# A change to a kernel

A Trainium2 kernel in Tile. Each change is traced through the code before it is run; then its result is given, and at the end why.

## The inputs

From the reference program:

~~~python
D_MODEL = 1024
BATCH = 1
SEQ = 512
DEPTH = 1
D_RNN = 1344
RNN_BLOCKS = 16
RNN_BLOCK_W = D_RNN // RNN_BLOCKS
RNN_CONV_W = 4
LRU_C = 8.0
N_HEADS = 16
N_KV = 4
HEAD_DIM = 64
GROUP = N_HEADS // N_KV
CMP_LEN = 32
CMP_STRIDE = 16
CMP_HIDDEN = 128
SEL_LEN = 64
N_SELECT = 16
WINDOW = 512
Q_BLOCK = 64
D_FF = 3 * D_MODEL
FFN_CONV_W = 3
EPS = 1e-6
NEG = -1e30
FORCE = 1e6
kernel_name = 'hybrid_rglru_nsa_convffn'
_drawn_inputs = setup_inputs
def setup_inputs(seed: int = 0) -> dict:
    key = jax.random.key(seed)
    k = jax.random.split(key, 28)
    def nrm(kk, shape, scale):
        return jax.random.normal(kk, shape, jnp.float32) * scale
    d, hd = D_MODEL, HEAD_DIM
    n_in = 2 * D_RNN + N_HEADS * hd + 6 * N_KV * hd + 3 * N_HEADS + 2 * d
    u = jax.random.uniform(k[9], (D_RNN,), jnp.float32, 0.9, 0.999)
    sg = u ** (1.0 / LRU_C)
    lam = jnp.log(sg) - jnp.log1p(-sg)
    return {
        'x': nrm(k[0], (BATCH, SEQ, d), 1.0),
        'norm1_g': 1.0 + nrm(k[1], (d,), 0.02),
        'w_in': nrm(k[2], (d, n_in), d ** -0.5),
        'rnn_conv_w': nrm(k[3], (RNN_CONV_W, D_RNN), RNN_CONV_W ** -0.5),
        'rnn_conv_b': nrm(k[4], (D_RNN,), 0.02),
        'rg_w_a': nrm(k[5], (RNN_BLOCKS, RNN_BLOCK_W, RNN_BLOCK_W), RNN_BLOCK_W ** -0.5),
        'rg_b_a': nrm(k[6], (D_RNN,), 0.02),
        'rg_w_x': nrm(k[7], (RNN_BLOCKS, RNN_BLOCK_W, RNN_BLOCK_W), RNN_BLOCK_W ** -0.5),
        'rg_b_x': nrm(k[8], (D_RNN,), 0.02),
        'lru_lambda': lam,
        'w_rnn_out': nrm(k[10], (D_RNN, d), D_RNN ** -0.5),
        'q_norm_g': 1.0 + nrm(k[11], (hd,), 0.02),
        'k_cmp_norm_g': 1.0 + nrm(k[12], (hd,), 0.02),
        'k_slc_norm_g': 1.0 + nrm(k[13], (hd,), 0.02),
        'k_win_norm_g': 1.0 + nrm(k[14], (hd,), 0.02),
        'cmp_pe_k': nrm(k[15], (CMP_LEN, hd), 0.1),
        'cmp_w1_k': nrm(k[16], (CMP_LEN * hd, CMP_HIDDEN), (CMP_LEN * hd) ** -0.5),
        'cmp_w2_k': nrm(k[17], (CMP_HIDDEN, hd), CMP_HIDDEN ** -0.5),
        'cmp_pe_v': nrm(k[18], (CMP_LEN, hd), 0.1),
        'cmp_w1_v': nrm(k[19], (CMP_LEN * hd, CMP_HIDDEN), (CMP_LEN * hd) ** -0.5),
        'cmp_w2_v': nrm(k[20], (CMP_HIDDEN, hd), CMP_HIDDEN ** -0.5),
        'w_attn_out': nrm(k[21], (N_HEADS * hd, d), (N_HEADS * hd) ** -0.5),
        'w_out': nrm(k[22], (d, d), d ** -0.5),
        'norm2_g': 1.0 + nrm(k[23], (d,), 0.02),
        'w_up': nrm(k[24], (d, 2 * D_FF), d ** -0.5),
        'ffn_conv_w': nrm(k[25], (FFN_CONV_W, 2 * D_FF), FFN_CONV_W ** -0.5),
        'ffn_conv_b': nrm(k[26], (2 * D_FF,), 0.02),
        'w_down': nrm(k[27], (D_FF, d), D_FF ** -0.5),
    }
def setup_inputs(seed=0):
    import zlib
    import numpy as np
    out = dict(_drawn_inputs(seed))
    spreads = {}
    factors = {'norm1_g': 6.662,
     'rg_b_a': 24.75,
     'rg_b_x': 8.0,
     'q_norm_g': 8.0,
     'k_cmp_norm_g': 50.155,
     'k_slc_norm_g': 8.0,
     'k_win_norm_g': 8.0,
     'cmp_pe_k': 8.0,
     'cmp_pe_v': 27.536,
     'norm2_g': 15.532,
     'ffn_conv_b': 15.375,
     'rnn_conv_b': 3.635}
    for name, (base, spread) in spreads.items():
        noise = np.random.default_rng([zlib.crc32(name.encode()), seed]).standard_normal(out[name].shape)
        drawn = base * np.exp(spread * noise) if base else spread * noise
        out[name] = jnp.asarray(drawn.astype(out[name].dtype))
    for name, factor in factors.items():
        out[name] = (out[name] * factor).astype(out[name].dtype)
    return out
~~~

## The kernel

This version passes the check below. Parts that the changes do not touch are left out, as marked.

~~~python
from contextlib import ExitStack, nullcontext
import numpy as np
import concourse.bass as bass
import concourse.tile as tile
from concourse import mybir
F32 = mybir.dt.float32
F32R = mybir.dt.float32r
I32 = mybir.dt.int32
AF = mybir.ActivationFunctionType
ALU = mybir.AluOpType
AX = mybir.AxisListType
PSUM = bass.MemoryType.PSUM
S = 512
D = 1024
D_RNN = 1344
D_FF = 3072
CH = 126
NCH = 11
NEG = -8e30
EPS = 1e-6
KO = D // 128
FC = D_FF // 128
# ... lines 23 to 35 left out
LAG = 2
STEPS = (1, 1, 2, 2, 0, 0)
CMP_AT, CSTEP = 3, 4
MS_L0, MS_L, KL1, KL2, QN_L = 4, 3, 12, 14, 6
MS1, RT1, SQ_W = 3, 9, 4
VP0 = 4
HPRI = 200
# ... lines 43 to 48 stand in the diff
RNN_STEPS = ("rx0 rx1 rx2 rx3 rg0 rx4 rx5 rg1 scan0 rgate0 rgate1 rg2 rgate2 rgate3 rx6 gelu0 rx7 rgate4 rgate5 rg3 "
             "scan1 rx8 rx9 rgate6 rx10 rgate7 gelu1 rgate8 rg4 rg5 scan2 rgate9 gelu2")
RNN_STEPS = [(s.rstrip("0123456789"), int(s.lstrip("abcdefghijklmnopqrstuvwxyz"))) for s in RNN_STEPS.split()]
MERGE = ("roa0 roa1 roa2 rob0 a0 a1 roa3 b0 b1 roa4 rob1 a2 b2 roa5 a3 b3 roa6 rob2 a4 b4 a5 b5 roa7 rob3 "
         "a6 b6 a7 b7").split()
def weight_plan():
    p = [("kc", 0, 1024), ("kc", 1, 1024), ("vc", 0, 1024), ("vc", 1, 1024)]
    p += [("ks", 0, 1024), ("kw", 0, 1024), ("w1k", 0, 1024), ("w1k", 1, 1024), ("q", 0, 1024)]
    p += [("w1v", 0, 1024), ("w1v", 1, 1024), ("q", 1, 1024), ("w2", 0, 192)]
    p += [("v0", 0, 912), ("v0", 1, 912), ("v0", 2, 608)]
    for k, c in FILLS:
        if k == "k":
            p += [("ks", c, 1024), ("kw", c, 1024)]
        elif k == "v":
            p += [("v1", 0, 1024), ("v1", 1, 1024)]
        elif k in ("q", "mga", "mgr"):
            p.append((k, c, 1024))
    p += [("ao", c, 1024) for c in range(8)]
    p += [(k, c, 256 if (k, c) == ("rg", 5) else 1024) for k, c in RNN_STEPS if k not in ("scan", "gelu")]
    for step in MERGE:
        p += [(step[:3], int(step[3:]), 1024)] if step[:2] == "ro" else []
    p += [("wo", c, 1024) for c in range(8)]
    for j in range(NPL):
        p += [("up", j, 1024), ("up", FC + j, 1024)]
# ... lines 73 to 79 stand in the diff
def drain(g):
    while True:
        try:
            next(g)
        except StopIteration as e:
            return e.value
def rows(c):
    return min(CH, D_RNN - CH * c)
class Kern:
    def __init__(self, tc, nc, a, out):
        self.tc, self.nc, self.a, self.out = tc, nc, a, out
        self.wpos = 0
        self.wpri = 0
        self.pool_lo = False
        self.wready = {}
        self.sum_steps = self.sums()
        self.sum_at = SUM_AT
        self.sum_done = NPL - 1
        self.rp2 = None
    def wtiles(self, rp=None, one=True):
        one = one and rp is not None
        raw = (rp or self.wp).tile([128, 1024], F32, name="wraw", bufs=1 if one else 2)
        hi = self.wp.tile([128, 1024], F32R, name="whi", bufs=3)
        lo = self.wp.tile([128, 1024], F32R, name="wlo", bufs=3)
        return raw, hi, lo
    def _wprep(self, i, rp=None, pri=None):
        nc = self.nc
        name, c, n = PLAN[i]
        more = self.rp2 if rp is None and i % 2 else None
# ... lines 109 to 114 stand in the diff
        if name in ("u1", "u2", "u3"):
            while self.sum_done < c:
                next(self.sum_steps)
            s = lambda n: self.ws[c][32 * n:32 * n + 32].rearrange("r (p x) -> (r p) x", p=4)
# ... lines 119 to 129 stand in the diff
        with self.tc.high_priority(self.wpri if pri is None else pri):
            self.last_hi = nc.scalar.copy(hi[:, :n], raw[:, :n])
            if self.pool_lo and (name, c) not in DVE_LO:
                for o in range(0, n, 256):
                    e = slice(o, min(o + 256, n))
                    nc.gpsimd.tensor_sub(lo[:, e], raw[:, e], hi[:, e].bitcast(F32))
            else:
                e = 512 if name == "rob" else n
                nc.vector.tensor_sub(lo[:, :e], raw[:, :e], hi[:, :e].bitcast(F32))
        if name == "rob":
            r = rows(NCH - 1)
            b = lambda x: x[:r, 512:].rearrange("p (m b c) -> p m b c", m=2, b=2)[:, :, 1]
            with self.tc.high_priority(HPRI):
                nc.vector.tensor_sub(b(hi), b(raw), b(hi).bitcast(F32))
        if name == "rg" and n == 1024:
            x = hi[:, 512:]
            with self.tc.high_priority(HPRI):
                nc.scalar.activation(x, x.bitcast(F32), AF.Copy, scale=self.cc[:, C_HL:C_HL + 1])
                nc.vector.scalar_tensor_tensor(x, lo[:, 512:].bitcast(F32), self.cc[:, C_HL + 1:C_HL + 2],
                                               x.bitcast(F32), ALU.mult, ALU.add)
        self.wready[(name, c)] = (hi, lo)
    def w(self, name, c, ahead=1):
        i = WIDX[(name, c)]
        while self.wpos <= min(i + ahead, len(PLAN) - 1):
            self._wprep(self.wpos)
            self.wpos += 1
        return self.wready.pop((name, c))
    def mm3(self, ps, wt, cols, rhs, first, last, rows=128):
        nc = self.nc
        wh, wl = (w[:rows, cols] for w in wt)
        xh, xl = (x[:rows] for x in rhs)
        nc.tensor.matmul(ps, wh, xh, start=first, stop=False)
        nc.tensor.matmul(ps, wh, xl, start=False, stop=False)
        nc.tensor.matmul(ps, wl, xh, start=False, stop=last)
    def proj_g(self, name, c):
        wt = self.w(name, c)
        ps = self.mmps()
        for k in range(KO):
            self.mm3(ps, wt, slice(128 * k, 128 * k + 128), (self.xh[:, k], self.xl[:, k]), k == 0, k == KO - 1)
            yield
        return ps
    def mmps(self):
        if self.early is None:
            return self.ps.tile([128, S], F32, name="mm", bufs=self.mmb)
        tag = EARLY[self.early]
        self.early += 1
        return self.ps.tile([128, S], F32, name="em", tag={"m": "mm", "S": "S"}[tag], bufs={"m": 2, "S": 3}[tag])
    def proj(self, name, c):
        return drain(self.proj_g(name, c))
    def split(self, hi, lo, src):
        self.nc.scalar.copy(hi, src)
        self.nc.vector.tensor_sub(lo, src, hi.bitcast(F32))
    def rsqrt(self, y, m, t):
        v = self.nc.vector
        v.tensor_scalar(y.bitcast(I32), m.bitcast(I32), -0.5, 1597463007.0, op0=ALU.mult, op1=ALU.add)
        v.tensor_mul(t, y, y)
        v.tensor_mul(t, t, m)
        v.scalar_tensor_tensor(t, t, -10.0 / 3, t, ALU.add, ALU.mult)
        v.scalar_tensor_tensor(y, t, 5.0, y, ALU.add, ALU.mult)
        v.tensor_mul(t, y, y)
        v.scalar_tensor_tensor(t, t, -0.5 * (3.0 / 8) ** 3, m, ALU.mult, ALU.mult)
        v.scalar_tensor_tensor(y, t, 1.5 * 3.0 / 8, y, ALU.add, ALU.mult)
    def norm_in(self, k, x, gcol):
# ... lines 193 to 195 left out
        return nc.vector.scalar_tensor_tensor(self.xl[:, k], x, g, self.xh[:, k].bitcast(F32), ALU.mult, ALU.subtract)
    def norm_sq(self, k, x, pool):
# ... lines 198 to 201 left out
        else:
            sq = pool.tile([128, S], F32, name="sq", bufs=2)
            nc.scalar.activation(sq, x, AF.Square)
            nc.gpsimd.tensor_tensor(self.sqa, self.sqa, sq, ALU.add)
    def build(self):
        tc, nc, a = self.tc, self.nc, self.a
        tp = lambda name, **kw: tc.tile_pool(name=name, bufs=1, reuse_waits="tile", **kw)
        L = ExitStack()
        with L:
            L.enter_context(tp("rpad", side="right")).tile([128, 56], F32, name="rpad")
            self.cst = L.enter_context(tp("cst"))
            self.wp = L.enter_context(tp("wp"))
            xp = self.xp = L.enter_context(tp("xp"))
            drp = self.drp = L.enter_context(tc.tile_pool(name="drp", bufs=1, space=bass.MemoryType.DRAM))
            self.mg = {}
            for n in ("mga", "mgr"):
                for c in range(8):
                    self.mg[n, c] = drp.tile([128, S], F32, name=f"{n}{c}")
# ... lines 220 to 228 left out
            R2 = ExitStack()
            with R2:
                with tp("at") as self.at, ExitStack() as at_ps, tc.manual_schedule(engines={mybir.EngineType.PE}):
                    self.ps = at_ps.enter_context(tp("psA", space=PSUM))
                    self.mmb = 2
                    self.early = 0
                    with tp("ea1", side="right") as self.ea:
                        pss = self.norm1()
                    with tp("ea2", side="right") as self.ea:
                        self.before_heads(pss)
                    self.early = None
                    otp = R2.enter_context(tp("otp", side="right"))
                    self.ot = otp.tile([128, KO, S], F32, name="ot")
                    self.mgo = at_ps.enter_context(tp("mgo"))
                    self.pool_lo = True
                    with tp("hd") as self.hd:
                        fills = self.heads()
                    otl = R2.enter_context(tp("otl", side="right"))
                    self.out_split(otl)
                    for _ in fills:
                        self.tick()
                    self.pool_lo = False
                mgp = L.enter_context(tp("mgp"))
                self.ma = mgp.tile([128, KO, S], F32, name="ma")
                PB = ExitStack()
                self.ps = PB.enter_context(tp("psB", space=PSUM))
                self.mmb = 7
                with tp("xr") as self.xr:
                    self.attn_out()
            with tp("hgp", side="right") as self.hgp:
                self.hgh, self.hgl = {}, {}
                self.wpri = HPRI
                with tp("rnn") as self.rn:
                    self.rnn()
                self.wpri = 0
                with tp("mrg") as self.mr:
# ... lines 265 to 267 left out
                    self.xn = mgp.tile([128, KO, S], F32, name="xn", tag="ma")
                    self.w_out()
            with tp("ff") as self.ff, tc.manual_schedule(engines={mybir.EngineType.PE}):
                self.ffn()
            PB.close()
    def run(self, g):
        while True:
# ... lines 275 to 279 left out
    def norm1(self):
        nc, a, at = self.nc, self.a, self.ea
# ... lines 282 to 290 left out
        c = [slice(n * j, n * j + n) for j in range(4)]
# ... lines 292 to 295 left out
        for _ in range(10):
            nc.tensor.matmul(msp, warm[:, 0:128], warm, start=True, stop=True)
        nc.vector.memset(self.ones.bitcast(F32), 1.0)
        pss = [self.mmps() for _ in range(2)]
        for j in range(4):
            for i in range(2):
                k = 2 * j + i
                raw, hi, lo = wt[i]
                self.split(hi[:, c[j]], lo[:, c[j]], raw[:, c[j]])
                xl = self.norm_in(k, x[:, k], P_G1)
                if i == 1:
                    for kk in (k - 1, k):
                        o = slice(128 * kk, 128 * kk + 128)
# ... lines 309 to 329 left out
        def token_rstd():
            ms = msp[:, 0:8].rearrange("p (t c) -> p t c", t=4)
# ... lines 332 to 353 left out
        nc, at = self.nc, self.at
# ... lines 355 to 361 left out
        self.pool_lo = True
# ... lines 363 to 371 left out
        for _ in range(VP0):
# ... lines 373 to 388 left out
        return self.ps.tile(shape, F32, name="sp", tag=tag, bufs=n)
    def heads(self):
# ... lines 391 to 400 left out
        for _ in range(6):
            next(S0, None)
            fill(1)
        cs = self.cmp_scores(0)
        drain(cs)
# ... lines 406 to 413 left out
        for h in range(16):
            nx = self.scores(h + 1) if h < 15 else iter(())
            at = self.attend(h, cur, mid)
            for step, ns in enumerate(STEPS):
# ... lines 418 to 420 left out
                if step == CMP_AT and h % 4 == 3 and h < 15:
                    cs = self.cmp_scores(h // 4 + 1)
# ... lines 423 to 426 left out
            if h < 15:
                cur = drain(nx)
# ... lines 429 to 453 left out
    def compress_in(self, kind, pss):
        nc, at = self.nc, self.ea
# ... lines 456 to 467 left out
        flat = lambda t: t.rearrange("p g m q -> p (g m q)")
# ... lines 469 to 478 left out
        nc, at = self.nc, self.ea
        ch = getattr(self, "ch" + kind)
        ps = self.mmps()[:, 0:272].rearrange("p (s g i) -> p s g i", s=2, g=4)
# ... lines 482 to 510 left out
    def compress_out(self):
        nc, at, keep = self.nc, self.ea, self.at
        w2h, w2l = self.w("w2", 0)
        hk, (hv, hvl) = self.hk, self.hv
        ps = self.mmps()[:, 0:256].rearrange("p (g d) -> p g d", g=4)
# ... lines 516 to 524 left out
        ps = self.mmps()[:, 0:128]
        self.mm3(ps, (w2h, w2l), slice(0, 128), (hk[:, 0], hk[:, 1]), True, True)
        kc = at.tile([128, 128], F32, name="kcn")
        k2 = at.tile([128, 128], F32, name="kc2")
# ... lines 529 to 533 left out
        def rest():
            ms = self.ps.tile([128, 128], F32, name="T", bufs=2)
# ... lines 536 to 542 left out
    def head_ms(self, ps, dst):
        nc, at = self.nc, self.at
# ... lines 545 to 547 left out
        def rest():
            ms = self.short_ps([128, 4, 2])
# ... lines 550 to 555 left out
        nc, at = self.nc, self.at
# ... lines 557 to 563 left out
    def k_pair(self, p):
        nc, at = self.nc, self.at
        raws = []
        msb = at.tile([128, 4, 4], F32, name="kms", bufs=2)
        for x, name in enumerate(("ks", "kw")):
            ps = yield from self.proj_g(name, p)
            raw = at.tile([128, S], F32, name="kraw", bufs=2)
# ... lines 571 to 592 left out
    def k_fin(self, g, x):
        nc, at = self.nc, self.at
# ... lines 595 to 597 left out
        raw = self.kraw[g // 2][x]
# ... lines 599 to 606 left out
        nc, at = self.nc, self.at
        ps = yield from self.proj_g("q", c)
# ... lines 609 to 623 left out
        nc, at = self.nc, self.at
# ... lines 625 to 656 left out
        nc, at = self.nc, self.at
# ... lines 658 to 660 left out
            ps = self.ps.tile([128, n], F32, name="mm", bufs=self.mmb)
# ... lines 662 to 671 left out
    def cmp_scores(self, g):
        nc, at = self.nc, self.at
        s = self.hd.tile([128, 4, 4, 32], F32, name="cs", bufs=1)
        lo = self.hd.tile([128, 4, 4, 32], F32, name="cl", bufs=1)
        for r2 in range(2):
            ps = self.ps.tile([128, 2, 4, 64], F32, name="S", bufs=3)
# ... lines 678 to 688 left out
        s3 = s.rearrange("p r t i -> p (r t) i")
        m = self.hd.tile([128, 16], F32, name="cmx", bufs=2)
        nc.vector.tensor_reduce(m, s3, axis=AX.X, op=ALU.max)
# ... lines 692 to 698 left out
        nc.vector.tensor_reduce(sm, s3, axis=AX.X, op=ALU.add)
# ... lines 700 to 707 left out
    def cmp_probs(self, g):
        nc, at = self.nc, self.at
        p = self.cp
        T = self.ps.tile([128, S], F32, name="T", bufs=2)
# ... lines 712 to 725 left out
        nc, at = self.nc, self.at
# ... lines 727 to 739 left out
            ps = self.ps.tile([128, len(xs), n], F32, name="S", bufs=3)
# ... lines 741 to 759 left out
    def attend(self, h, s, mid):
        nc, at = self.nc, self.at
# ... lines 762 to 765 left out
        first = [True]
        def pv(lhsT, rhs, q0, last=False):
# ... lines 768 to 771 left out
        for bank in ([(0, 0)], [(0, 1), (0, 3)], [(1, 1), (1, 3)], [(1, 0)], [(0, 2), (1, 2)]):
            T = self.ps.tile([128, S], F32, name="T", bufs=2)
# ... lines 774 to 816 left out
    def attn_out(self):
# ... lines 818 to 823 left out
        for m in range(8):
            wt = self.w("ao", m)
            ps = self.ps.tile([128, S], F32, name="mm", bufs=self.mmb)
# ... lines 827 to 831 left out
            ins = nc.vector.tensor_mul(self.ma[:, m], ps, self.ma[:, m]).ins
# ... lines 833 to 870 left out
    def rnn(self):
# ... lines 872 to 876 left out
        def rx(c):
# ... lines 878 to 889 left out
            self.split(xch, xcl, xc)
            if (c ^ 1) < NCH:
                st[c ^ 1] = rn.tile([128, S], F32R, name="st", bufs=4)
                i = slice(0, 42) if c % 2 else slice(84, 126)
# ... lines 894 to 896 left out
        def gates(t, xs):
# ... lines 898 to 901 left out
            for o in range(n)[::-1]:
                for gi in range(2):
                    pss[o, gi] = self.ps.tile([128, S], F32, name="mm", bufs=self.mmb)
                    b = gi * n + o
                    self.mm3(pss[o, gi], wt, slice(128 * b, 128 * b + 128), xs[o][1:], True, n == 1, rows(2 * t + o))
            for o in range(n)[::-1]:
# ... lines 908 to 918 left out
                res.append((c, r, iv))
            return res
        def scan(batch):
            av = {}
            for c, r, iv in batch:
# ... lines 924 to 928 left out
                nc.vector.scalar_tensor_tensor(r, tm, 1.0, r, ALU.add, ALU.mult)
            for c, r, iv in batch:
                self.tab(r, r, AF.Sqrt, scale=-1.0)
                nc.vector.tensor_mul(iv, iv, r)
                nc.vector.tensor_tensor_scan(iv, av[c], iv, 0.0, ALU.mult, ALU.add)
                hc[c] = iv
        def rgate(c):
            ps = self.proj("rgate", c)
            gs[c] = self.hgp.tile([128, S], F32, name="g", tag=f"l{c}")
            if c < 8:
                self.last_g = nc.scalar.copy(gs[c], ps)
            else:
                with self.tc.high_priority(HPRI):
# ... lines 942 to 944 left out
        def gelu(cs):
            for c in cs:
# ... lines 947 to 952 left out
                self.split(self.hgh[c][:n], self.hgl[c][:n], hg[:n])
                if c == NCH - 1:
                    self.hgb = self.hgp.tile([128, S], F32R, name="hgb")
                    nc.scalar.copy(self.hgb[:n], hg[:n])
# ... lines 957 to 959 left out
        for step in RNN_STEPS:
# ... lines 961 to 963 left out
            elif kind == "rg":
                hs[n] = gates(n, [xs[c] for c in range(2 * n, min(2 * n + 2, NCH))])
            elif kind == "scan":
                scan(sum((hs[t] for t in range(2 * n, 2 * n + 2)), []))
            elif kind == "rgate":
# ... lines 969 to 971 left out
    def merge(self):
        nc, mr = self.nc, self.mr
        sg, ps = {}, {}
        def part(m, w, cs):
            for i, c in enumerate(cs):
                self.mm3(ps[m], w, slice(128 * i, 128 * i + 128), (self.hgh[c], self.hgl[c]), c == 0, False, CH)
        def early(m):
# ... lines 979 to 982 left out
            ps[m] = self.ps.tile([128, S], F32, name="mm", bufs=self.mmb)
            part(m, w, range(8))
        for step in MERGE:
# ... lines 986 to 988 left out
            elif kind == "rob":
                wh, wl = self.w("rob", m)
            elif kind == "a":
# ... lines 992 to 995 left out
            else:
# ... lines 997 to 1001 left out
                self.split(self.mh[:, m], self.ml[:, m], sg[m])
    def w_out(self):
        nc, mr = self.nc, self.mr
        for m in range(8):
            wt = self.w("wo", m)
            ps = self.ps.tile([128, S], F32, name="mm", bufs=self.mmb)
            for k in range(KO):
                self.mm3(ps, wt, slice(128 * k, 128 * k + 128), (self.mh[:, k], self.ml[:, k]), k == 0, k == KO - 1)
            xr = mr.tile([128, S], F32, name="xr", bufs=2)
            nc.sync.dma_start(xr, self.a["x"][:, m])
            nc.vector.tensor_add(self.xn[:, m], ps, xr)
        for m in range(8):
            self.norm_in(m, self.xn[:, m], P_G2)
        for m in range(8):
            self.norm_sq(m, self.xn[:, m], mr)
        self.wpri = HPRI
        man = self.tc.manual_schedule(engines={mybir.EngineType.PE})
        man.__enter__()
        ps = [self.proj("up", 0)]
        ms = self.ps.tile([128, S], F32, name="misc")[:, 0:8].rearrange("p (t c) -> p t c", t=4)
        for t in range(4):
            nc.tensor.matmul(ms[:, t], self.sqa[:, 128 * t:128 * t + 128], self.cc[:, C_ONE:C_ONE + 2],
# ... lines 1024 to 1027 left out
        with self.tc.high_priority(HPRI):
            nc.vector.tensor_scalar(m, ms[:, :, 0], 1.0 / D, EPS, op0=ALU.mult, op1=ALU.add)
            self.rsqrt(y, m, w)
            nc.scalar.copy(e, y.rearrange("p (t o) -> p t o", o=1).to_broadcast([128, 4, 128]))
        ps.append(self.proj("up", FC))
        with self.tc.high_priority(HPRI):
            pt = self.ps.tile([128, S], F32, name="mm", bufs=self.mmb)
            for t in range(4):
                nc.tensor.transpose(pt[:, 128 * t:128 * t + 128], e[:, t], self.ident)
            nc.scalar.copy(self.rstd, pt)
        man.__exit__(None, None, None)
        self.up0 = ps
    def sums(self):
        nc, a = self.nc, self.a
        self.ws = {}
        def first(j, h):
            if h == 0:
                self.ws[j] = self.drp.tile([128, 2048], F32, name=f"ws{j}")
            o = slice(64 * h, 64 * h + 64)
            nc.sync.dma_start(self.ws[j][o], a["wi"][j, o])
        def add(j, o, src):
            nc.gpsimd.dma_start(self.ws[j][o], src, accum_op=ALU.add, max_dma_last_dim=8192)
        js = list(range(NPL, FC))
        for n in range(len(js) + 3):
            for h in range(2):
                if n < len(js):
                    first(js[n], h)
                    yield
            if 0 <= n - 1 < len(js):
                add(js[n - 1], slice(0, 64), a["wa"][js[n - 1]])
            if 0 <= n - 2 < len(js):
                add(js[n - 2], slice(96, 128), self.ws[js[n - 2]][32:64])
            if 0 <= n - 3 < len(js):
# ... lines 1061 to 1066 stand in the diff
        nu = 2 * FC
        f = [ff.tile([128, 8, S], F32, name="f0")]
        fs = lambda j: f[j // 8][:, j % 8]
        npw = self.npw
        def conv(src, c, neg=False):
            tap = lambda j: npw[:, j * FC + c - FC:j * FC + c - FC + 1] if neg else pc(P_FW, j * nu + c)
            y = ff.tile([128, S], F32, name="y", bufs=4)
            nc.scalar.activation(y, src, AF.Identity, bias=pc(P_FB, c), scale=tap(2))
            for j in (1, 0):
                n = 2 - j
                nc.vector.scalar_tensor_tensor(y[:, n:], src[:, 0:S - n], tap(j), y[:, n:], ALU.mult, ALU.add)
            return y
        def plain(c):
            ps = self.up0.pop(0) if self.up0 else self.proj("up", c)
            nc.vector.tensor_mul(ps, ps, self.rstd)
            return conv(ps, c)
# ... lines 1083 to 1091 stand in the diff
                nc.vector.scalar_tensor_tensor(x[:, k], self.xn[:, k], pc(P_G2, k), self.rstd, ALU.mult, ALU.mult)
                if k % 4 == 3:
                    yield
            lo, hi = slice(0, 256), slice(256, 512)
            b11, b12, b21, b22 = x[:, 0:4, lo], x[:, 0:4, hi], x[:, 4:8, lo], x[:, 4:8, hi]
            t = lambda: tmp.tile([128, 4, 256], F32, name="t", bufs=3)
            op("b11", b11)
            t1 = t()
            nc.vector.tensor_sub(t1, b11, b12)
# ... lines 1101 to 1103 left out
            nc.vector.scalar_tensor_tensor(t2, t1, -1.0, b22, ALU.mult, ALU.subtract)
# ... lines 1105 to 1107 left out
            nc.vector.tensor_sub(t3, b22, b12)
            yield
            op("t3", t3)
            op("b22", b22)
# ... lines 1112 to 1114 left out
            nc.vector.scalar_tensor_tensor(t4, t2, -1.0, b21, ALU.mult, ALU.subtract)
# ... lines 1116 to 1118 left out
        def prod(ps, w, o, name, start=False):
            for k in range(4):
                c = slice(o + 128 * k, o + 128 * k + 128)
                xh, xl = (x[:, k] for x in SB[name])
                nc.tensor.matmul(ps, w[0][:, c], xh, start=start and k == 0, stop=False, skip_group_check=True)
                nc.tensor.matmul(ps, w[0][:, c], xl, start=False, stop=False, skip_group_check=True)
                nc.tensor.matmul(ps, w[1][:, c], xh, start=False, stop=(k == 3), skip_group_check=True)
        def seed(j):
            r0 = self.ps.tile([128, S], F32, name="mm", bufs=self.mmb)
            r1 = self.ps.tile([128, S], F32, name="mm", bufs=self.mmb)
            a, d, c, e = r0[:, 0:256], r0[:, 256:512], r1[:, 0:256], r1[:, 256:512]
            w = self.w("u1", j, WLEAD)
            prod(a, w, 0, "b11", True)
            prod(c, w, 512, "t2", True)
            w = self.w("u2", j, WLEAD)
# ... lines 1134 to 1141 stand in the diff
                nc.vector.tensor_tensor(c, e, ac, ALU.add)
                self.last_sum = nc.vector.tensor_tensor(e, c, ad[:, 256:512], ALU.add)
            return r0, r1
        def rest(j, r0, r1):
            w = self.w("u3", j, WLEAD)
            prod(r0[:, 256:512], w, 0, "b22")
            prod(r0[:, 0:256], w, 512, "b21")
            w = self.w("u4", j, WLEAD)
            prod(r1[:, 0:256], w, 0, "t4")
# ... lines 1151 to 1157 stand in the diff
                yg = plain(j)
                nc.scalar.activation(yg, yg, AF.Gelu_apprx_tanh)
                next(steps, None)
                gated(j, yg, plain(FC + j))
                next(steps, None)
# ... lines 1163 to 1213 stand in the diff
    sizes = [D_RNN, D_RNN, 1024] + [256] * 6 + [48, 1024, 1024]
    names = ["rx", "rgate", "q", "kc", "vc", "ks", "vs", "kw", "vw", "ng", "mgr", "mga"]
    wi, o = {}, 0
    for n, s in zip(names, sizes):
        wi[n] = w_in[:, o:o + s]
        o += s
    def kmaj(w):
        return w.reshape(-1, 128, w.shape[1]).transpose(1, 0, 2)
    chans = [slice(CH * c, min(CH * c + CH, D_RNN)) for c in range(NCH)]
# ... lines 1223 to 1234 left out
    def up(c):
        return kmaj(np.asarray(i["w_up"])[:, 128 * c:128 * c + 128])
    W = np.zeros((len(PLAN), 128, 1024), f)
    for t, (n, c, cols) in enumerate(PLAN):
        if n in ("rx", "rgate"):
            w = wi[n][:, chans[c]]
            if n == "rx":
                more = wi["rgate"][:, 1260:1304] if c == NCH - 1 else wi["rgate"][:, 1304 + 2 * c:1306 + 2 * c]
            else:
                more = wi["rgate"][:, 1324 + 2 * c:1326 + 2 * c]
            b = kmaj(np.concatenate([w, more], 1))
        elif n in ("q", "kc", "vc", "ks", "kw", "mgr", "mga"):
            b = kmaj(wi[n][:, 128 * c:128 * c + 128])
        elif n == "v0":
            v = np.concatenate([wi["vs"][:, :128], wi["vw"][:, :128], wi["ng"]], 1)
            b = kmaj(v)[:, 3 * c:3 * c + 3]
        elif n == "v1":
            v = np.concatenate([wi["vs"][:, 128:], wi["vw"][:, 128:]], 1)
            b = kmaj(v)[:, 4 * c:4 * c + 4]
        elif n in ("w1k", "w1v"):
            b = kmaj(np.asarray(i["cmp_w1_" + n[2]]))[:, 8 * c:8 * c + 8]
        elif n == "w2":
            w2k, w2v = np.asarray(i["cmp_w2_k"]), np.asarray(i["cmp_w2_v"])
            b = np.concatenate([w2k, w2k, w2v], 1)
        elif n == "ao":
            b = kmaj(np.asarray(i["w_attn_out"])[:, 128 * c:128 * c + 128])
        elif n == "rg":
            cs = range(2 * c, min(2 * c + 2, NCH))
            b = [gate_block(np.asarray(i[w]), co, co) for w in ("rg_w_a", "rg_w_x") for co in cs]
            if len(cs) == 2:
                for w in ("rg_w_a", "rg_w_x"):
                    for co in cs:
                        z = gate_block(np.asarray(i[w]), co, co ^ 1)
                        k = slice(84, 126) if co % 2 else slice(0, 42)
                        b.append(np.concatenate([z[k], z[k], z[k], np.zeros((2, 128), f)]))
            b = np.stack(b, 1)
        elif n == "roa":
            b = ro[:, :8, 128 * c:128 * c + 128]
        elif n == "rob":
            b = [ro[:, k, 128 * m:128 * m + 128] for m in (2 * c, 2 * c + 1) for k in (8, 9)]
            for m in (2 * c, 2 * c + 1):
                r = ro[:84, 10, 128 * m:128 * m + 128]
                z = np.zeros((2, 128), f)
                b += [np.concatenate([r, r[h:h + 42], z]) for h in (0, 42)]
            b = np.stack(b, 1)
        elif n == "wo":
            b = kmaj(np.asarray(i["w_out"])[:, 128 * c:128 * c + 128])
        elif n == "up":
            b = up(c)
        elif n == "u1":
            b = np.concatenate([up(c)[:, 0:4], np.zeros((128, 4, 128), f)], 1)
        elif n == "u2":
            continue
        elif n == "u3":
            b = np.concatenate([np.zeros((128, 4, 128), f), up(c)[:, 4:8]], 1)
# ... lines 1290 to 1296 stand in the diff
    for j in range(NPL, FC):
        g, v = up(j), up(FC + j)
        w0[j] = np.stack([g[:, 0:4], v[:, 0:4], g[:, 4:8], g[:, 0:4]])
        wa[j] = np.stack([v[:, 0:4], v[:, 4:8]])
    pp = np.zeros((128, NP_), f)
    pp[:, P_G1:P_G1 + 8] = np.asarray(i["norm1_g"]).reshape(8, 128).T
    pp[:, P_G2:P_G2 + 8] = np.asarray(i["norm2_g"]).reshape(8, 128).T
    for col, n in ((P_KS, "k_slc_norm_g"), (P_KW, "k_win_norm_g"), (P_KC, "k_cmp_norm_g"), (P_QG, "q_norm_g")):
        pp[:, col] = np.tile(np.asarray(i[n]), 2)
# ... lines 1306 to 1313 left out
    nu = 2 * FC
    for j in range(3):
        pp[:, P_FW + j * nu:P_FW + (j + 1) * nu] = np.asarray(i["ffn_conv_w"])[j].reshape(nu, 128).T
    pp[:, P_FB:P_FB + nu] = np.asarray(i["ffn_conv_b"]).reshape(nu, 128).T
# ... lines 1318 to 1332 left out
    def pe_pad(pe):
        p = np.asarray(pe).reshape(2, 8, 2, 64).transpose(2, 3, 1, 0).reshape(128, 1, 8, 2)
# ... lines 1335 to 1337 left out
    x = np.asarray(i["x"])[0].T.reshape(8, 128, S).transpose(1, 0, 2)
    arrays = {"w": W, "pp": pp, "cc": cc, "pek": pe_pad(i["cmp_pe_k"]), "pev": pe_pad(i["cmp_pe_v"]),
              "x": x, "wi": w0.reshape(FC, 128, 2048), "wa": wa.reshape(FC, 64, 2048)}
    return {k: np.ascontiguousarray(v) for k, v in arrays.items()}
def kernel(**inputs):
# ... lines 1343 to 1352 left out
    y = np.asarray(r.results[0]["out_0"])
    return np.ascontiguousarray(y.transpose(1, 0, 2).reshape(D, S).T)[None]
~~~

## The check

Each version is built for the chip and then run in the instruction-level simulator with its race detector on. The run must end, and the outputs must be finite and agree with the reference within bounds. A version can fail by a data race, a semaphore race, a deadlock, NaN or inf, wrong values, a read of memory that it has not written, or a refusal by the build. The simulator fills memory that was never written with NaN and refuses most reads of bytes that still belong to an earlier tile. Tile gives a tile its slot at its first write; tiles of one tag take their slots in the order in which the code first writes them, while other ready work may be reordered; a deadlock over slots is found when the kernel is built.

## Change 1, to the kernel above

~~~diff
--- before.py
+++ after.py
@@ -43,6 +43,9 @@
 DVE_LO = (("q", 0), ("w1v", 0))
 NPL = 6
 DLAST = 2
+def pair(n):
+    k = 8 * (n // 4) + n % 4
+    return k, k + 4
 SUM_AT, SUM_RATE = 20, ((43, 1.0), (66, 2.4), (82, 16.0), (116, 2.0), (999, 3.0))
 WLEAD = 2
 EARLY = "mmSSSmmSSmmm"
@@ -73,7 +76,10 @@
     p += [("u1", NPL, 1024), ("u2", NPL, 1024)]
     for j in range(NPL, FC):
         p += [("u1", j + 1, 1024), ("u2", j + 1, 1024)] * (j + 1 < FC) + [("u3", j, 1024), ("u4", j, 512)]
-    p += [("dn", c, 1024) for c in range(24)]
+    for n in range(FC // 2):
+        p += [("d1", n, 1024), ("d2", n, 1024)]
+    for n in range(FC // 2):
+        p += [("d3", n, 1024), ("d4", n, 512)]
     return p
 PLAN = weight_plan()
 WIDX = {(n, c): i for i, (n, c, _) in enumerate(PLAN)}
@@ -109,6 +115,11 @@
         if name == "w2":
             raw = self.ea.tile([128, n], F32, name="w2r")
             hi, lo = (self.wp.tile([128, 1024], F32R, name=t, bufs=3) for t in ("whi", "wlo"))
+        elif name in ("d1", "d2"):
+            if name == "d1" and 0 < c < FC // 2 - 1:
+                self.down_sums(c + 1)
+            raw = self.dn_raw.pop((name, c))
+            hi, lo = (self.wp.tile([128, 1024], F32R, name=t, bufs=3) for t in ("whi", "wlo"))
         else:
             raw, hi, lo = self.wtiles(rp or more, more is None)
         w = self.a["w"][i, :, :n]
@@ -119,11 +130,19 @@
             q = {"u1": ((0, 512, w[:, 0:512]), (512, 1024, s(3))),
                  "u2": ((0, 512, s(0)), (512, 1024, s(1))),
                  "u3": ((0, 512, s(2)), (512, 1024, w[:, 512:1024]))}[name]
+        elif name in ("d1", "d2"):
+            q = ()
+        elif name == "d3":
+            s3 = self.dd.tile([128, 512], F32, name="s3", bufs=2)
+            nc.sync.dma_start(s3, self.ds[c])
+            q = ((512, 1024, w[:, 512:1024]),)
         else:
             q = ((0, n, w),)
         for o, e, src in q:
             dma = nc.sync.dma_start(raw[:, o:e], src)
-        while self.sum_at <= i:
+        if name == "d3":
+            nc.gpsimd.tensor_tensor(raw[:, 0:512], s3, raw[:, 512:1024], ALU.add)
+        while self.sum_at <= i and q:
             with self.tc.issue_after(dma.ins):
                 next(self.sum_steps, None)
             self.sum_at += next(r for n, r in SUM_RATE if self.sum_at < n)
@@ -1061,6 +1080,21 @@
                 add(js[n - 3], slice(64, 96), self.ws[js[n - 3]][96:128])
                 self.sum_done = js[n - 3]
             yield
+    def down_sums(self, n):
+        nc = self.nc
+        p, b = (self.fd, 1) if n == 0 else (self.dd, 2)
+        g = p.tile([128, 1024], F32, name="dg", bufs=b)
+        v = p.tile([128, 512], F32, name="dv", bufs=b)
+        s = p.tile([128, 1024], F32, name="ds", bufs=b)
+        i = WIDX[("d1", n)]
+        nc.sync.dma_start(g, self.a["w"][i])
+        nc.sync.dma_start(v, self.a["w"][i + 1, :, 512:])
+        add = lambda o, x, y: nc.gpsimd.tensor_tensor(o, x, y, ALU.add)
+        add(s[:, 512:], g[:, 512:], v)
+        add(s[:, 0:512], g[:, 0:512], g[:, 512:])
+        add(g[:, 512:], g[:, 0:512], s[:, 512:])
+        nc.sync.dma_start(self.ds[n], g[:, 512:])
+        self.dn_raw[("d1", n)], self.dn_raw[("d2", n)] = g, s
     def ffn(self):
         nc, ff = self.nc, self.ff
         pc = lambda base, c: self.pp[:, base + c:base + c + 1]
@@ -1083,9 +1117,14 @@
         def gated(j, yg, yv):
             nc.gpsimd.tensor_mul(fs(j), yg, yv)
         SB = {}
-        ff.tile([128, 8], F32, name="opad")
+        FO = ExitStack()
+        tp = lambda name, **kw: self.tc.tile_pool(name=name, bufs=1, reuse_waits="tile", **kw)
+        for _ in range(4):
+            ff.tile([128, S], F32, name="y", bufs=4)
+        fo = FO.enter_context(tp("fo"))
+        fo.tile([128, 8], F32, name="opad")
         def op(name, src):
-            SB[name] = [ff.tile([128, 4, 256], F32R, name=name + h) for h in ("h", "l")]
+            SB[name] = [fo.tile([128, 4, 256], F32R, name=name + h) for h in ("h", "l")]
             self.split(*SB[name], src)
         def prep(x, tmp):
             for k in range(KO):
@@ -1134,8 +1173,8 @@
             prod(d, w, 512, "t1")
             prod(e, w, 0, "t3")
             with self.tc.high_priority(HPRI):
-                ad = ff.tile([128, S], F32, name="ad", bufs=2)
-                ac = ff.tile([128, 256], F32, name="ac", bufs=2)
+                ad = fo.tile([128, S], F32, name="ad", bufs=2)
+                ac = fo.tile([128, 256], F32, name="ac", bufs=2)
                 nc.scalar.copy(ad, r0)
                 nc.vector.tensor_tensor(ac, c, ad[:, 0:256], ALU.add)
                 nc.vector.tensor_tensor(d, d, ac, ALU.add)
@@ -1151,7 +1190,7 @@
             yg = conv(r0, j)
             nc.scalar.activation(yg, yg, AF.Gelu_apprx_tanh)
             gated(j, yg, conv(r1, FC + j, True))
-        with self.tc.tile_pool(name="xt", bufs=1, reuse_waits="tile") as xt:
+        with tp("xt", side="right") as xt:
             x = xt.tile([128, KO, S], F32, name="xs")
             steps = prep(x, xt)
             for j in range(NPL):
@@ -1163,51 +1202,143 @@
             for _ in steps:
                 pass
         f += [self.xp.tile([128, 8, S], F32, name="f" + t, tag=t) for t in ("xh", "xl")]
-        ff.tile([128, 56], F32, name="fpad")
-        with self.tc.tile_pool(name="fd", bufs=1, reuse_waits="tile") as fd:
-            self.rp2 = fd
+        self.dn_raw = {}
+        self.ds = [self.drp.tile([128, 512], F32, name=f"dn{n}") for n in range(FC // 2)]
+        with tp("fd", side="right") as fd:
+            self.fd = self.rp2 = fd
+            fd.tile([128, 8], F32, name="fdpad")
             part = seed(NPL)
             for j in range(NPL, FC):
                 nx = seed(j + 1) if j + 1 < FC else None
+                if nx is None:
+                    self.down_sums(0)
+                    first = self.down_ops(0, fd, 1, fs)
                 rest(j, *part)
                 part = nx
-            self.down(fd, fs)
-    def down(self, fd, fs):
-        nc = self.nc
-        ps = [self.ps.tile([128, S], F32, name="mm", bufs=self.mmb) for _ in range(7)]
-        ps.append(self.ps.tile([128, S], F32, name="misc"))
-        ops = {}
-        def get(k):
-            w = self.w("dn", k, 2 if k < 2 else 1)
-            h, l = (fd.tile([128, S], F32R, name=n, bufs=4) for n in ("fh", "fl"))
-            nc.scalar.copy(h, fs(k))
-            with self.tc.issue_after(self.last_sum.ins):
-                nc.vector.tensor_sub(l, fs(k), h.bitcast(F32))
-            ops[k] = (w, (h, l))
-        def mm(m, k, c=slice(0, S)):
-            w, x = ops[k]
-            self.mm3(ps[m][:, c], w, slice(128 * m, 128 * m + 128), [t[:, c] for t in x], k == 0, k == FC - 1 and c.stop == S)
-        get(0)
-        get(1)
-        for ms in (range(0, 4), range(4, 8)):
-            for k in range(2):
-                for m in ms:
-                    mm(m, k)
-        for k in range(2, FC - DLAST):
-            get(k)
-            for m in range(8):
-                mm(m, k)
-        for k in range(FC - DLAST, FC):
-            get(k)
-        for m in range(8):
+            FO.close()
+            with tp("dd") as self.dd:
+                self.down(fs, first)
+    def down_ops(self, n, pool, bufs, fs):
+        nc, v = self.nc, self.nc.vector
+        k1, k2 = pair(n)
+        f1, f2 = fs(k1), fs(k2)
+        b11, b12, b22 = f1[:, 0:256], f1[:, 256:512], f2[:, 256:512]
+        t = pool.tile([128, 2, 256], F32, name="dt", bufs=bufs)
+        h, l = (pool.tile([128, 4, 256], F32R, name=x, bufs=bufs) for x in ("dh", "dl"))
+        flat = lambda x: x.rearrange("p a c -> p (a c)")
+        v.tensor_sub(t[:, 0], b11, b12)
+        nc.gpsimd.tensor_tensor(t[:, 1], b22, b12, ALU.subtract)
+        v.scalar_tensor_tensor(b12, t[:, 0], -1.0, b22, ALU.mult, ALU.subtract)
+        self.split(flat(h[:, 0:2]), flat(l[:, 0:2]), f1)
+        self.split(flat(h[:, 2:4]), flat(l[:, 2:4]), flat(t))
+        return h, l
+    def down_ops2(self, n, pool, bufs, fs):
+        nc, v = self.nc, self.nc.vector
+        k1, k2 = pair(n)
+        f1, f2 = fs(k1), fs(k2)
+        h, l = (pool.tile([128, 4, 256], F32R, name=x, bufs=bufs) for x in ("dh", "dl"))
+        flat = lambda x: x.rearrange("p a c -> p (a c)")
+        v.scalar_tensor_tensor(f1[:, 0:256], f1[:, 256:512], -1.0, f2[:, 0:256], ALU.mult, ALU.subtract)
+        self.split(flat(h[:, 0:2]), flat(l[:, 0:2]), f2)
+        self.split(h[:, 2], l[:, 2], f1[:, 0:256])
+        return h, l
+    def down(self, fs, first):
+        nc, dd = self.nc, self.dd
+        N, lo, hi = FC // 2, slice(0, 256), slice(256, 512)
+        banks = [self.ps.tile([128, S], F32, name="mm", bufs=self.mmb) for _ in range(7)]
+        banks.append(self.ps.tile([128, S], F32, name="misc"))
+        r = [(banks[2 * p], banks[2 * p + 1]) for p in range(4)]
+        dd.tile([128, 8], F32, name="ddpad")
+        self.down_sums(1)
+        X = {0: first}
+        W = {}
+        def mm(ps, w, o, x, i, start=False, stop=False):
+            c = slice(o, o + 128)
+            nc.tensor.matmul(ps, w[0][:, c], x[0][:, i], start=start, stop=False, skip_group_check=True)
+            nc.tensor.matmul(ps, w[0][:, c], x[1][:, i], start=False, stop=False, skip_group_check=True)
+            nc.tensor.matmul(ps, w[1][:, c], x[0][:, i], start=False, stop=stop, skip_group_check=True)
+        def get1(n):
+            if n not in X:
+                X[n] = self.down_ops(n, dd, 3, fs)
+            W[n] = self.w("d1", n, WLEAD), self.w("d2", n, WLEAD)
+        def one(p, n):
+            (w1, w2), x, (r0, r1), o = W[n], X[n], r[p], 128 * p
+            last = n == N - 1
+            mm(r0[:, lo], w1, o, x, 0, n == 0, last)
+            mm(r1[:, lo], w1, 512 + o, x, 1, n == 0, last)
+            mm(r0[:, hi], w2, 512 + o, x, 2, False, last)
+            mm(r1[:, hi], w2, o, x, 3, False, last)
+        def mix(p):
+            r0, r1 = r[p]
+            a, d, c, e = r0[:, lo], r0[:, hi], r1[:, lo], r1[:, hi]
+            with self.tc.high_priority(HPRI):
+                ad = dd.tile([128, S], F32, name="ad", bufs=2)
+                ac = dd.tile([128, 256], F32, name="ac", bufs=2)
+                nc.scalar.copy(ad, r0)
+                nc.vector.tensor_tensor(ac, c, ad[:, lo], ALU.add)
+                nc.vector.tensor_tensor(d, d, ac, ALU.add)
+                nc.vector.tensor_tensor(c, e, ac, ALU.add)
+                nc.vector.tensor_tensor(e, c, ad[:, hi], ALU.add)
+        def get2(n):
+            X[n] = self.down_ops2(n, dd, 3, fs)
+            W[n] = self.w("d3", n, WLEAD), self.w("d4", n, WLEAD)
+        def two(p, n, which="dac"):
+            (w3, w4), x, (r0, r1), o = W[n], X[n], r[p], 128 * p
+            last = n == N - 1
+            for s in which:
+                if s == "d":
+                    mm(r0[:, hi], w3, o, x, 1, False, last)
+                elif s == "a":
+                    mm(r0[:, lo], w3, 512 + o, x, 0, False, last)
+                else:
+                    mm(r1[:, lo], w4, o, x, 2, False, last)
+        def store(p, j, cs):
+            m = p + 4 * j
             o = self.ff.tile([128, S], F32, name="y", bufs=4)
-            cs = (slice(0, S),) if m < 7 else (slice(0, S // 2), slice(S // 2, S))
             for c in cs:
-                for k in range(FC - DLAST, FC):
-                    mm(m, k, c)
-            for c in cs:
-                nc.vector.tensor_add(o[:, c], ps[m][:, c], self.xn[:, m, c])
+                if j:
+                    nc.vector.tensor_sub(o[:, c], self.xn[:, m, c], r[p][1][:, c])
+                else:
+                    nc.vector.tensor_add(o[:, c], r[p][0][:, c], self.xn[:, m, c])
                 nc.sync.dma_start(self.out[:, m, c], o[:, c])
+        get1(0)
+        get1(1)
+        for ps in ((0, 1), (2, 3)):
+            for n in range(2):
+                for p in ps:
+                    one(p, n)
+        for n in range(2, N - DLAST):
+            get1(n)
+            for p in range(4):
+                one(p, n)
+        for n in range(N - DLAST, N):
+            get1(n)
+        for p in range(4):
+            for n in range(N - DLAST, N):
+                one(p, n)
+            mix(p)
+        get2(0)
+        get2(1)
+        for p in range(4):
+            for n in range(2):
+                two(p, n)
+        for n in range(2, N - DLAST):
+            get2(n)
+            for p in range(4):
+                two(p, n)
+        for n in range(N - DLAST, N):
+            get2(n)
+        for p in range(3):
+            for n in range(N - DLAST, N):
+                two(p, n)
+            store(p, 0, (slice(0, S),))
+            store(p, 1, (slice(0, S),))
+        for s in "cda":
+            for n in range(N - DLAST, N):
+                two(3, n, s)
+            if s == "c":
+                store(3, 1, (slice(0, S),))
+        store(3, 0, (hi, lo))
 def lay_out(i):
     f = np.float32
     w_in = np.asarray(i["w_in"])
@@ -1290,7 +1421,13 @@
         elif n == "u4":
             b = up(FC + c)[:, 4:8]
         else:
-            b = np.asarray(i["w_down"])[128 * c:128 * c + 128]
+            k1, k2 = pair(c)
+            b = np.array(np.asarray(i["w_down"])[128 * k1:128 * k1 + 128] if n == "d1" else
+                         np.asarray(i["w_down"])[128 * k2:128 * k2 + 128])
+            if n == "d3":
+                b = np.concatenate([b[:, 512:], b[:, :512]], 1)
+            elif n == "d4":
+                b = b[:, 512:]
         W[t, :, :cols] = b.reshape(128, cols)
     w0 = np.zeros((FC, 4, 128, 4, 128), f)
     wa = np.zeros((FC, 2, 128, 4, 128), f)
~~~

### Trace

1. The diff, in its order.
 - `pair(n)`: maps n in 0..11 to two row blocks of `w_down`.
 - Plan: 24 `dn` entries become d1/d2 for n in 0..11, then d3/d4 for n in 0..11.
 - `_wprep`: d1/d2 take raw data from `dn_raw` and hi/lo from tags `whi`/`wlo`; d3 reads DRAM `ds[c]` into `s3` and forms a sum on the Pool engine; the `sum_steps` loop gains `and q`.
 - `down_sums`: tags `dg`, `dv`, `ds` in `fd` or `dd`; writes DRAM `ds[n]`.
 - `ffn`: new left pool `fo` for the split operands, `ad`, `ac`; `xt` and `fd` on the right side.
 - `down_ops`, `down_ops2`: tags `dt`, `dh`, `dl`; overwrite halves of `fs(k)`.
 - `down`: seven `mm` banks and `misc` in four pairs; steps `one`, `mix`, `two`, `store`.
 - `lay_out`: blocks for d1 to d4.

2. Does `pair` cover every block once? n=0 gives 0,4; n=3 gives 3,7; n=4 gives 8,12; n=11 gives 19,23. All 24 appear once. It closes.

3. Weight algebra. Let the k1 rows hold A11 | A21 and the k2 rows A12 | A22. `down_sums` loads g = A11 | A21 and v = A22. The first add gives s[512:] = A21+A22, the second s[0:512] = A11+A21, the third g[512:] = A11+A21+A22. The second add reads g[512:] in code before the third overwrites it, and Tile orders that as a write after a read. For d3, `lay_out` gives A22 | A12; only columns 512:1024 (A12) are loaded, and the Pool add writes A12 + `s3` into 0:512. d4 holds A22 in 512 columns.

4. Activation algebra. `down_ops` gives t0 = b11-b12 and t1 = b22-b12, and replaces b12 by -t0-b22. `one` accumulates A11·b11 in a, (A11+A21+A22)·(b12 as replaced) in c, (A21+A22)·t0 in d, (A11+A21)·t1 in e. `mix` gives d = d+c+a, then c = e+c+a, then e = that c plus the old d. `two` adds (A12+A11+A21+A22)·b22 to d, A12·b21 to a, A22·T4 to c, where `down_ops2` forms T4 = -(replaced b12)-b21. This is the Winograd form with the lower row negated, and `xn - r1` restores the sign. Expanding a+d's half: A11·b12 + A12·b22 results. The values close.

5. PSUM bits. At n=0 `r0[:, lo]` has start=True, and `r0[:, hi]` has start=False in the same bank. The Trainium skill's PSUM page states that the first matmul's clear covers the whole 2 KiB bank, so the hi half's bits are clear and its first write overwrites. `r1` repeats this. After `mix`, VectorE and ScalarE writes leave the bits set, so `two` adds. Each `mix` instruction has one PSUM tensor input and one SBUF input. This closes.

6. Who writes `dn_raw` before its pop? `down_sums(0)` runs before `rest(23)`, whose `u4` lookahead of 2 prepares d1 and d2 of n=0. `down_sums(1)` runs before `get1(0)`, whose lookahead prepares d1 of n=1, which calls `down_sums(2)`. At c=10 `down_sums(11)` runs; at c=11 none does. All twelve exist. For d1/d2 `q` is empty, so the stale `dma` name is not reached. Is `fd` still open when `rp2` serves d3/d4? `with tp("dd")` stands inside `with tp("fd", ...)`, so it is.

7. How many weight tiles are live at once? Each `w` result is one `whi` and one `wlo`, and both tags have `bufs=3`; d1 and d2 take `self.wp.tile([128, 1024], F32R, name=t, bufs=3)`. The removed `get(0)`, `get(1)` held one weight each, two in all. The new `get1(n)` holds two: `self.w("d1", n, WLEAD), self.w("d2", n, WLEAD)`. So `get1(0)`, `get1(1)` call for four.

8. First trips on TensorE. The loop `for ps in ((0, 1), (2, 3))`, `for n in range(2)`, `for p in ps` gives: one(0,0), one(1,0), one(0,1), one(1,1), one(2,0), one(3,0), one(2,1), one(3,1). `one(p, n)` reads both w1 and w2 of n. Hence d1_0 and d2_0 are read last in one(3,0), the sixth call, and d1_1 and d2_1 first in one(0,1), the third.

9. Slots. The tiles before are u3_23 and u4_23; they release after `rest(23)`. In plan order d1_0, d2_0, d1_1 fill the three `whi` slots. The fourth, d2_1, is first written by `nc.scalar.copy(hi[:, :n], raw[:, :n])` and needs a slot. The earliest candidate is d1_0's, freed after one(3,0); d2_0's frees there too, and d1_1's later still.

10. Can one(3,0) run before one(0,1)? `ffn` runs under `tc.manual_schedule(engines={mybir.EngineType.PE})`, so TensorE keeps the code's order, and one(0,1) stands ahead. one(0,1) reads `w2` of n=1 in `mm(r0[:, hi], w2, 512 + o, x, 2, ...)`, that is d2_1. So d2_1's copy waits for one(3,0), one(3,0) stands behind one(0,1), and one(0,1) waits for d2_1. `wlo` forms the same cycle. Does another slot serve? `wtiles` varies only the raw pool by `rp2`; hi and lo always come from `wp` with three slots. The cycle holds.

11. Middle and last trips. For n=2..9 all four p of one n precede the next, so two live weights fit in three slots and the third prefetches. At the end of phase one, d1 and d2 of n=10 and 11 are fetched together and p=0 uses both n before p=1 uses n=10: four live again, the same cycle. Phase two repeats it with d3_0, d4_0, d3_1, d4_1, and with n=10, 11.

12. Remaining places. `dh` and `dl` with `bufs=3` hold at most two n plus one. `y` has four slots, and each `store` releases one after its DMA. `s3` and the Pool adds touch SBUF only, legal for that engine. The Pool sum into `raw` follows the DMA of A12 by Tile's tracking. The pool total rests on lines left out, so no space sum can be formed.

13. Weighing: values, PSUM bits and sums close. The four-weight window over three slots is a cycle on every schedule that keeps TensorE's order, and it is met while the build assigns slots, ahead of any run. The forecast is a deadlock over slots of `whi`/`wlo` at one(0,1).

Verdict before the run: it deadlocks (chance of passing: 4 in 100).

### Result

The version deadlocked.

~~~text
DeadlockException: Deadlock detected!
Tile wraw_10689 (needed by I-10694, InstDMACopy from kernel.py::142) is waiting for a slot of tag 'wraw' (without tag= or offset=, a tile's tag is its name) of pool 'fd' (bufs=2); all of that tag's slots are held by wraw_10521, wraw_10667.
Tile wraw_10698 (needed by I-10701, InstDMACopy from kernel.py::142) is waiting for a slot of tag 'wraw' (without tag= or offset=, a tile's tag is its name) of pool 'wp' (bufs=2); all of that tag's slots are held by wraw_10530, wraw_10676.
Tile whi_9766 (needed by I-9768, InstTensorCopy from kernel.py::150) is waiting for a slot of tag 'whi' (without tag= or offset=, a tile's tag is its name) of pool 'wp' (bufs=3); all of that tag's slots are held by whi_9677, whi_9705, whi_9762.
Tile dv_9979 (needed by I-9982, InstDMACopy from kernel.py::1091) is waiting for a slot of tag 'dv' (without tag= or offset=, a tile's tag is its name) of pool 'dd' (bufs=2); all of that tag's slots are held by dv_9781, dv_9904.
Tile dh_10044 (needed by I-10051, InstTensorCopy from kernel.py::199) is waiting for a slot of tag 'dh' (without tag= or offset=, a tile's tag is its name) of pool 'dd' (bufs=3); all of that tag's slots are held by dh_9771, dh_9894, dh_9969.
Tile dg_9903 (needed by I-9906, InstDMACopy from kernel.py::1090) is waiting for a slot of tag 'dg' (without tag= or offset=, a tile's tag is its name) of pool 'dd' (bufs=2); all of that tag's slots are held by dg_9753, dg_9780.
Tile dt_10268 (needed by I-10272, InstTensorTensor from kernel.py::1230) is waiting for a slot of tag 'dt' (without tag= or offset=, a tile's tag is its name) of pool 'dd' (bufs=3); all of that tag's slots are held by dt_10043, dt_10118, dt_10193.
Tile ds_9782 (needed by I-9785, InstTensorTensor from kernel.py::1092) is waiting for a slot of tag 'ds' (without tag= or offset=, a tile's tag is its name) of pool 'dd' (bufs=2); all of that tag's slots are held by ds_9746, ds_9755.
[cut]
~~~

## Trying a fix

Steps 9 and 10 found it: `whi_9766` is likely d2_1's, and `whi_9677`, `whi_9705`, `whi_9762` those of d1_0, d2_0, d1_1, filling `bufs=3`. The cut message's other tags likely queue behind it. Step 11's three windows need the same cure: finish each n first.

~~~diff
--- before.py
+++ after.py
@@ -1302,39 +1302,21 @@
                     nc.vector.tensor_add(o[:, c], r[p][0][:, c], self.xn[:, m, c])
                 nc.sync.dma_start(self.out[:, m, c], o[:, c])
-        get1(0)
-        get1(1)
-        for ps in ((0, 1), (2, 3)):
-            for n in range(2):
-                for p in ps:
-                    one(p, n)
-        for n in range(2, N - DLAST):
+        for n in range(N):
             get1(n)
             for p in range(4):
                 one(p, n)
-        for n in range(N - DLAST, N):
-            get1(n)
-        for p in range(4):
-            for n in range(N - DLAST, N):
-                one(p, n)
-            mix(p)
-        get2(0)
-        get2(1)
-        for p in range(4):
-            for n in range(2):
-                two(p, n)
-        for n in range(2, N - DLAST):
+                if n == N - 1:
+                    mix(p)
+        for n in range(N - 1):
             get2(n)
             for p in range(4):
                 two(p, n)
-        for n in range(N - DLAST, N):
-            get2(n)
+        get2(N - 1)
         for p in range(3):
-            for n in range(N - DLAST, N):
-                two(p, n)
+            two(p, N - 1)
             store(p, 0, (slice(0, S),))
             store(p, 1, (slice(0, S),))
         for s in "cda":
-            for n in range(N - DLAST, N):
-                two(3, n, s)
+            two(3, N - 1, s)
             if s == "c":
                 store(3, 1, (slice(0, S),))
~~~

Each n now finishes for all four p before the next n's products, so two weights are needed at once and three slots suffice, with no added space. `mix` still follows every phase-one product of its p, and each `store` its last one. The new order wants all eight banks at n=0, which only waits for the last `rest`. The deadlock may have hidden a race or a precision fault, hence a moderate chance. Chance of passing: 72 in 100.

The patched version passed the check.

The run confirms that finishing each n first builds and passes the check; the patched version was not run on a chip. The patch cures the fault with three slots kept. It gives up the two-n interleaving at both ends of each phase; `mix` and the first stores of a p now follow the products of n=10 for all four p. No printed line reads `DLAST` any more.

## Why change 1 failed

A slot returns only after the last access to its tile, which for these weight tiles is a read. So at each read in TensorE's fixed order, the weight read and the weights that come before it in the tag and are still to be read must fit in the tag's slots together. `manual_schedule` around `self.ffn()` in `build` fixes that order, and `bufs=3` in the `whi` and `wlo` tile calls on `wp` sets the three slots. Before the change `get(k)` kept one weight per k, so the same interleaving of two k needed two.

On a chip. The build stops while the instructions are being ordered, so no program exists and nothing reaches a chip.

The trace in hindsight. The forecast was right, and steps 7 to 10 decided it.

Step 5 is false in "Each `mix` instruction has one PSUM tensor input and one SBUF input": `nc.scalar.copy(ad, r0)` has a PSUM input only; the four `tensor_tensor` calls fit. Step 6 is false in "whose `u4` lookahead of 2 prepares d1 and d2 of n=0": the `u3` call reaches d1 of n=0, and the `u4` call adds d2. It is also false in "the stale `dma` name": `dma` is a local name of `_wprep`, so for d1 and d2 it would be unbound, though it is indeed not reached.

The later windows in step 11 were never shown to fail alone: the build stopped first, and the patched version has none of them. The space sum in step 12 rested on left-out lines; the patched version, which adds no tile, builds.

To carry over. When a change makes each step hold more tiles of one tag than before, count the tiles live at once in every window that interleaves steps, and compare that with the tag's `bufs` under the fixed order of the engine that reads them.
